# A change to a kernel

A Trainium2 kernel in raw Bass. Each change is traced through the code before it is run; then its result is given, and at the end why.

## The inputs

From the reference program:

~~~python
D_MODEL = 1024
BATCH = 1
SEQ = 128
DEPTH = 1
DEC_BATCH = 1
DEC_SEQ = 256
PAST_LEN = 128
GRID_W = 64
EPS = 1e-6
GLA_HEADS = 4
GLA_DK = 64
GLA_DV = 128
GLA_GATE_RANK = 16
GLA_GATE_NORM = 16.0
GLA_CHUNK = 32
GLA_KEY_W = GLA_HEADS * GLA_DK
GLA_VAL_W = GLA_HEADS * GLA_DV
MLA_HEADS = 4
Q_LORA = 256
KV_LORA = 128
NOPE_DIM = 64
ROPE_DIM = 32
V_DIM = 128
QK_DIM = NOPE_DIM + ROPE_DIM
MLA_OUT_W = MLA_HEADS * V_DIM
ROPE_THETA = 10000.0
ATTN_BLOCK = 128
MIX_W = GLA_VAL_W + MLA_OUT_W
IN_WIDTHS = (GLA_KEY_W, GLA_KEY_W, GLA_VAL_W, GLA_VAL_W, GLA_GATE_RANK, GLA_GATE_RANK, Q_LORA, KV_LORA, ROPE_DIM)
D_IN = sum(IN_WIDTHS)
N_EXPERTS = 64
TOP_K = 8
N_GROUPS = 8
TOPK_GROUPS = 4
D_EXPERT = 256
ROUTED_SCALE = 2.5
MOE_BLOCK = 128
kernel_name = 'hybrid_gla_mla_moe_diffusion_step'
~~~

The reference program's inputs, by name, type and shape:

~~~text
x_prompt: float32 [1, 128, 1024]
x_sample: float32 [1, 256, 1024]
c: float32 [1, 1024]
state_gla_fwd: float32 [1, 1, 4, 64, 128]
state_gla_bwd: float32 [1, 1, 4, 64, 128]
cache_mla_ckv: float32 [1, 1, 128, 128]
cache_mla_krope: float32 [1, 1, 128, 32]
c_ctx: float32 [1024]
w_ada: float32 [1, 1024, 6144]
b_ada: float32 [1, 6144]
g_norm1: float32 [1, 1024]
g_norm2: float32 [1, 1024]
w_in: float32 [1, 1024, 1984]
w_gk_fwd: float32 [1, 16, 256]
b_gk_fwd: float32 [1, 256]
w_gk_bwd: float32 [1, 16, 256]
b_gk_bwd: float32 [1, 256]
g_gla_out: float32 [1, 128]
g_q_lora: float32 [1, 256]
w_uq: float32 [1, 256, 384]
g_kv_lora: float32 [1, 128]
w_ukv: float32 [1, 128, 768]
g_qk_q: float32 [1, 96]
g_qk_k: float32 [1, 96]
w_out: float32 [1, 1024, 1024]
w_router: float32 [1, 1024, 64]
b_router: float32 [1, 64]
w_exp_gate: float32 [1, 64, 1024, 256]
w_exp_up: float32 [1, 64, 1024, 256]
w_exp_down: float32 [1, 64, 256, 1024]
w_sh_gate: float32 [1, 1024, 256]
w_sh_up: float32 [1, 1024, 256]
w_sh_down: float32 [1, 256, 1024]
~~~

## The kernel

This version passes the check below. Parts that the changes do not touch are left out, as marked.

~~~python
from contextlib import ExitStack
import numpy as np
import concourse.bass as bass
from concourse import mybir
F32 = mybir.dt.float32
F32R = mybir.dt.float32r
BF16 = mybir.dt.bfloat16
I32 = mybir.dt.int32
ALU = mybir.AluOpType
ACT = mybir.ActivationFunctionType
AX = mybir.AxisListType
P = 128
D = 1024
NC = D // P
NT = 3
TOK = NT * P
# ... lines 17 to 21 left out
NE, NG, TOPG, TOPK, DE = 64, 8, 4, 8, 256
# ... lines 23 to 26 left out
SLOT = 64
QTR = 32
QPU = P // QTR
PAIR = 2 * P
WIDE = 13
PINNED = (0, 1)
FREE = NE - len(PINNED)
NMAIN = NE // 2
NOVER = 56
NUNIT = NMAIN + NOVER // 2
UNITS = NUNIT + 2
NJOB = NE + NOVER
QMAIN, QOVER = NMAIN * QPU, 2 * NOVER
GCOL = 2 * QPU + 2
def shape_constants():
    i = np.arange(P)
    ident = np.eye(P, dtype=np.float32)
    before = (i[:, None] <= i[None, :]).astype(np.float32)
    after = (i[:, None] >= i[None, :]).astype(np.float32)
    strict = (i[:, None] < i[None, :]).astype(np.float32)
    half = ROPE // 4
# ... lines 48 to 56 left out
    earlier = np.broadcast_to((np.arange(NG)[None, :] < np.arange(NG)[:, None]).reshape(1, NG * NG), (P, NG * NG))
    over = np.broadcast_to(np.arange(NOVER).astype(np.float32), (P, NOVER))
    percol = np.arange(P)[:, None]
    last = 2 * NE * TOK
# ... lines 61 to 63 left out
    slots = np.where(np.isin(i, PINNED), SLOT + QTR, SLOT)[:, None]
    unit, quarter = np.arange(NMAIN)[:, None], np.arange(QPU)[None, :]
    wide = (unit > 0) & (unit <= WIDE)
    first = quarter < np.where(wide, 3, 2)
# ... lines 68 to 70 left out
    turned = np.array([0, 2, 1, 0])[None, :]
    within = np.where(wide, turned, quarter % 2).reshape(1, -1)
    qoff = np.broadcast_to(QTR * np.concatenate([within, (np.arange(QOVER) % 2)[None]], 1), (P, QMAIN + QOVER))
    step = np.broadcast_to(SLOT * np.arange(TOK // SLOT), (P, TOK // SLOT))
    four = np.broadcast_to(4 * np.arange(NOVER // 4), (P, NOVER // 4))
    token = np.broadcast_to((TOK - np.arange(TOK)).astype(np.float32), (P, TOK))
    mine = (i[:, None] // QTR == (np.arange(2 * QPU) % QPU)[None, :]).astype(np.float32)
    number = TOK - i[:, None] - P * np.arange(NT)[None, :]
# ... lines 79 to 103 left out
def build(nc, A, O):
    ctx = ExitStack()
    with ctx:
        base = (nc.sbuf_base + 63) // 64 * 64
        def at(name, off, shape, dt=F32):
            return nc.alloc_sbuf_tensor_at(name, shape, dt, offset=base + int(off * KB))
        def sem(name):
            return ctx.enter_context(nc.semaphore(name))
# ... lines 112 to 160 left out
        ident, strict, ones = (keep[:, k * P:(k + 1) * P] for k in range(3))
        slotrow = keep[:, 3 * P:3 * P + PAIR]
# ... lines 163 to 205 left out
        ps = ctx.enter_context(nc.psum_tensor("ps", [P, 8, 512], F32))
# ... lines 207 to 212 left out
        S = {n: sem(n) for n in names}
# ... lines 214 to 224 left out
        xg = at("xg", 10, [P, 2, D])
        slot_row = at("slot_row", 18, [P, 2], I32)
# ... lines 227 to 234 left out
        posq = at("posq", 5.5, [P, NT, UNITS * QPU])
        jobs = at("jobs", 9.5, [1, NJOB + 2], I32)
        gmov = at("gmov", 182, [P, NT, UNITS, GCOL], F32R)
# ... lines 238 to 242 left out
        raw_dn[1].append([w[:] for w in split_dn])
        yhigh = at("yhigh", 124, [P, 2, D], F32R)
        ylow = at("ylow", 132, [P, 2, D], F32R)
        xs = at("xs", 62, [P, NC, PAIR])
        ys = at("ys", 70, [P, 2, D], F32R)
# ... lines 248 to 256 stand in the diff
            o += CW[n][1]
        def lc(n):
            return late[:, LCW[n][0]:LCW[n][0] + LCW[n][1]]
        token, mine, number = lc("token"), lc("mine"), lc("number")
        gt2 = at("gt2", 22, [P, 2, D])
        h2_dram = nc.dram_tensor("h2_spill", [TOK, D], F32, kind="Internal").ap()
# ... lines 263 to 274 left out
        score, select, weight, picked = (rtile(NT, NE) for _ in range(4))
# ... lines 276 to 280 left out
        posp = rtile(NT, NE)
        ncol = rtile(2)
        rank, wide, narrow, cap, excess, ntile, base, end, pcount = (rtile(1) for _ in range(9))
        kcmp, ownm = rtile(NE), rtile(QMAIN)
        cmpc = rtile(TOK // SLOT)
        owner, owner2, offs = rtile(NOVER), rtile(NOVER), rtile(NOVER)
        poT, gaT = rtile(NT, P), rtile(NT, P)
        pcmp = rtile(NOVER // 4)
        slots = sm(4)
        gtok, gslot = slots[:, 0:2], slots[:, 2:4]
        next_slots = sm(4)
        gtmp = sm(2, 2 * QPU)
        maskb = rtb[:, 0:3 * NE].rearrange("p (t e) -> p t e", e=NE)
        strictb, onesb = rtb[:, 3 * NE:3 * NE + P], rtb[:, 3 * NE + P:3 * NE + 2 * P]
        slotsb, countb = rtb[:, 3 * NE + 2 * P:4 * NE + 2 * P], rtb[:, 4 * NE + 2 * P:]
        ss3, v3, r3, t3 = sm(NT), sm(NT), sm(NT), sm(NT)
        ssa, va = sm(1), sm(1)
# ... lines 298 to 304 stand in the diff
        gu_in = [sem(f"gu_in{k}") for k in range(2)]
        dn_in = [sem(f"dn_in{k}") for k in range(2)]
        block = ctx.enter_context(nc.Block())
        lat = [(0, 0), (1, 1), (1, 2)]
# ... lines 309 to 317 left out
        freed_no, freed_all = {}, 0
# ... lines 319 to 324 left out
        wo = [f"wo{t}{n}" for t in range(NT) for n in range(2)] + [f"sg{t}" for t in range(NT)]
        wo_no = {n: k for k, n in enumerate(wo)}
        hr = [f"{n}{t}{x}" for t in range(NT) for n, x in (("h", 0), ("h", 1), ("r", ""))] \
            + [f"sa{t}" for t in range(NT)] + [f"sd{t}{n}" for t in range(NT) for n in range(2)]
        hr_no = {n: k for k, n in enumerate(hr)}
        NADA = 16
        def mbank(n, w=512):
            return ps[:, 5 + misc_no[n] % 3, 0:w]
        def pbank(n, w=512):
            return ps[:, proj_no[n] % 4, 0:w]
# ... lines 335 to 341 stand in the diff
        last_order = [(n, t) for n in range(2) for t in (1, 2, 0)]
        last_bank = (4, 5, 6, 7, 0, 3)
        scale_order = [(n, s) for n in range(2) for s in (1, 0)]
        @block.sync
        def _(sp):
# ... lines 347 to 412 left out
            sp.wait_ge(S["misc_done"], misc_no["pv2"] + 1)
            sp.dma_start(x1[:, 1:3, :], A["x_sample"][0].rearrange("(t p) d -> p t d", p=P)).then_inc(S["x1_in"], 16)
            sp.wait_ge(S["misc_done"], misc_no["o2"] + 1)
# ... lines 416 to 419 left out
            def load_gu(half, experts, js=(0, 1)):
                for j in js:
                    e = experts[j]
                    sp.dma_start(raw_gu[half][j][:, 0], gate_of(e)).then_inc(gu_in[half], 16)
                    sp.dma_start(raw_gu[half][j][:, 1], up_of(e)).then_inc(gu_in[half], 16)
            def load_dn(half, experts):
                for j, e in enumerate(experts):
                    if half and j:
                        for f in range(2):
                            sp.dma_start(split_dn[f][:], down_of(e)[:, f]).then_inc(dn_in[half], 8 * 2)
                    else:
                        sp.dma_start(whole_dn[half][j][:], down_of(e)).then_inc(dn_in[half], 16)
# ... lines 432 to 437 left out
            def experts_of(unit, js=(0, 1)):
                return [sp.value_load(jobs[0:1, bass.ds(unit * 2 + j, 1)] if not isinstance(unit, int)
                                      else jobs[0:1, unit * 2 + j:unit * 2 + j + 1], min_val=0, max_val=NE - 1) for j in js]
            sp.dma_start(w_shgu[:, 0], rows_pc(A["w_sh_gate"][0], DE)).then_inc(S["shgu_in"], 16)
            sp.dma_start(w_shgu[:, 1], rows_pc(A["w_sh_up"][0], DE)).then_inc(S["shgu_in"], 16)
            sp.dma_start(late[:], A["c_late"]).then_inc(S["late_in"], 16)
            sp.dma_start(whole_dn[0][0][:], down_of(PINNED[0])).then_inc(dn_in[0], 16)
            for t in range(NT):
                if t == 2:
                    sp.wait_ge(S["wo_done"], wo_no["wo21"] + 1)
                    load_gu(0, PINNED)
                    sp.dma_start(whole_dn[0][1][:], down_of(PINNED[1])).then_inc(dn_in[0], 16)
                sp.wait_ge(S["h2_ready"], t + 1)
                sp.dma_start(h2_dram[t * P:(t + 1) * P], h2[:, t]).then_inc(S["h2_out"], 16)
            sp.dma_start(w_shd[:], A["w_sh_down"][0].rearrange("(p c) n -> p c n", c=2)).then_inc(S["shd_in"], 16)
            sp.wait_ge(S["jobs_ready"], 1)
            second = experts_of(1, (0,))
            load_gu(1, second, (0,))
            second += experts_of(1, (1,))
            load_dn(1, second)
# ... lines 458 to 466 stand in the diff
                    sp.wait_ge(S["up_done"], u + 1)
                    load_gu(half, experts)
                    sp.wait_ge(S["y_done"], 2 * u + 4)
                    load_dn(half, experts)
# ... lines 471 to 477 left out
        def _(pe):
            def mm(out, l, r, first, last):
                return nc.tensor.matmul(out, l, r, start=first, stop=last)
            def open_misc(n):
                k = misc_no[n]
                if k >= 3:
                    if misc[k - 3] in act_misc:
                        pe.wait_ge(S["misc_act"], act_misc.index(misc[k - 3]) + 1)
                    else:
                        pe.wait_ge(S["misc_sb"], freed_no[misc[k - 3]])
                return mbank(n)
# ... lines 489 to 559 left out
            first, second = range(NC // 2), range(NC // 2, NC)
# ... lines 561 to 771 left out
            def shared_up(t, cs=range(NC)):
                if cs[0] == 0:
                    pe.wait_ge(S["shgu_in"], 32)
                    pe.wait_ge(S["wo_sb"], wo_no[f"sg{t}"] - 2)
                o = wbank(f"sg{t}")
                for c in cs:
                    last = mm(o, h2T[:, c, t * P:(t + 1) * P], w_shgu[:, :, c, :], c == 0, c == NC - 1)
                if cs[-1] == NC - 1:
                    last.then_inc(S["wo_done"], 1)
            def shared_turn(t):
                pe.wait_ge(S["sh_a_ready"], t + 1)
                o = open_hr(f"sa{t}")
                for f in range(2):
                    last = nc.tensor.transpose(o[:, f * P:(f + 1) * P], sh_a[t][:, f::2], ident)
                last.then_inc(S["hr_done"], 1)
            def shared_down(t):
                pe.wait_ge(S["shd_in"], 16)
                pe.wait_ge(S["hr_sb"], hr_no[f"sa{t}"] + 1)
                for n in range(2):
                    o = open_hr(f"sd{t}{n}")
                    for f in range(2):
                        last = mm(o, sh_aT[t][:, f, :], w_shd[:, f, n * 512:(n + 1) * 512], f == 0, f == 1)
                    last.then_inc(S["hr_done"], 1)
# ... lines 795 to 817 left out
            out_half(2, 1, range(2, NC))
            shared_up(0, range(6))
            h2_t(2)
            shared_up(0, range(6, NC))
# ... lines 822 to 828 stand in the diff
                last.then_inc(S["gates_done"], 1)
            pe.wait_ge(S["mask_ready"], 1)
            pe.wait_ge(S["late_in"], 16)
            o = open_misc("pos")
# ... lines 833 to 835 left out
            last.then_inc(S["misc_done"], 1)
# ... lines 837 to 842 left out
            mm(o[0:NE, NE:NE + 2], lc("minus")[0:1], ident[0:1, 0:2], False, True).then_inc(S["misc_done"], 1)
# ... lines 844 to 846 left out
            mm(o[0:1, 0:NE].rearrange("p (u j) -> p u j", j=2), lc("percol")[0:NE],
               ownm[0:NE].rearrange("e (u q) -> e u q", q=QPU)[:, :, 0::QPU - 1], True, True).then_inc(S["misc_done"], 1)
            pe.wait_ge(S["misc_sb"], freed_no["pos"])
            for n, z in (("tabP", posp), ("tabG", weight)):
                o = open_misc(n)
                if n == "tabG":
                    pe.wait_ge(S["weight_ready"], NT)
# ... lines 854 to 861 stand in the diff
                for t in range(NT):
                    last = mm(o[:, t * QMAIN:(t + 1) * QMAIN], z[0:NE, t, :], ownm[0:NE], True, True)
                last.then_inc(S["misc_done"], 1)
            pe.wait_ge(S["cnt_sb"], 1)
            o = open_misc("start")
# ... lines 867 to 895 stand in the diff
            def up(p, half, wide):
                u = 2 * p + half
                pe.wait_ge(gu_in[half], 64 * p + 64)
                pe.wait_ge(S["gated"], u + 1)
                for c in range(NC):
                    if c == 0:
                        pe.wait_ge(S["xs_act"], 2 * p + half + 1)
                    if c == 4:
                        pe.wait_ge(S["xs_dve"], 2 * p + half + 1)
                    for a, b, j in columns(wide):
                        last = mm(ps[a:b, 0, :], xs[:, c, half * P + a:half * P + b], raw_gu[half][j][:, :, c, :], c == 0, c == NC - 1)
                last.then_inc(S["up_done"], 1)
            def turn(p, half, more):
                u = 2 * p + half
                pe.wait_ge(S["gated"], u + 2)
                pe.wait_ge(S["ast_ready"], u + 1)
                if half == 1:
                    pe.wait_ge(S["next_ready"], p + 2 if more else p + 1)
                for f in range(2):
                    last = nc.tensor.transpose(ps[:, 3, f * P:(f + 1) * P], act_a[:, f::2], ident)
                last.then_inc(S["turned"], 1)
            def down(p, half, wide):
# ... lines 918 to 921 left out
                pe.wait_ge(S["yl_done"], 2 * u + 2)
                for n in range(2):
# ... lines 924 to 926 left out
                    last.then_inc(S["y_done"], 1)
            def scatter(p, half, ks):
                i = 2 * p + half
                pe.wait_ge(S["place_ready"], i + 1)
                pe.wait_ge(S["yl_done"], 2 * i + 2)
                for k in ks:
                    if half or k > 3:
                        pe.wait_ge(S["acc_done"], 6 * i + k - 3)
                    elif k == 2:
                        pe.wait_ge(S["xs_act"], 2 * p + 2)
                    elif k == 3:
                        pe.wait_ge(S["xs_dve"], 2 * p + 2)
                    t, n = k // 2, k % 2
                    for z in range(2):
                        last = mm(ps[:, 4 + (6 * half + k) % 4, :], place[:, 1 - half, t * P:(t + 1) * P],
                                  ys[:, z, n * 512:(n + 1) * 512], z == 0, z == 1)
                    last.then_inc(S["scat_done"], 1)
            def scaled(k, unit, opens):
                n, t = last_order[k]
                h = slice(n * 512, (n + 1) * 512)
                if opens:
# ... lines 948 to 967 stand in the diff
            gate_slots(2)
            pe.wait_ge(S["hr_sb"], len(hr))
            down(0, 0, False)
            up(0, 1, True)
            scatter(0, 1, range(3))
            turn(0, 1, True)
            scatter(0, 1, range(3, 6))
            for half in range(2):
                pe.wait_ge(xg_in[half], 32)
                for n in range(2):
                    pe.wait_ge(S["acc_done"], 9 + 2 * half + n)
# ... lines 979 to 981 left out
            n_pairs = pe.value_load(jobs[0:1, NJOB:NJOB + 1], min_val=NMAIN // 2, max_val=NUNIT // 2)
            final = pe.value_load(jobs[0:1, NJOB + 1:NJOB + 2], min_val=NMAIN // 2 - 1, max_val=NUNIT // 2 - 1)
            def pair(p, wide, more=True):
# ... lines 985 to 988 left out
                if more:
                    pe.wait_ge(S["pick_ready"], p + 2)
# ... lines 991 to 997 left out
                if more:
                    for half in range(2):
                        pe.wait_ge(xg_in[half], 16 * p + 32)
                        for n in range(2):
                            pe.wait_ge(S["acc_done"], 12 * p + 9 + 2 * half + n)
# ... lines 1003 to 1030 left out
        def _(act):
            chain = [0]
            def own(i):
                chain[0] += 1
                i.then_inc(S["act_chain"], 1)
                act.wait_ge(S["act_chain"], chain[0])
# ... lines 1037 to 1131 left out
            def h2_take(t):
                for n in range(1 if t == 2 else 2):
                    act.wait_ge(S["hr_done"], hr_no[f"h{t}{n}"] + 1)
                    nc.scalar.copy(h2T[:, 4 * n:4 * n + 4, t * P:(t + 1) * P],
                                   hbank(f"h{t}{n}").rearrange("p (c j) -> p c j", c=4)).then_inc(S["hr_sb"], 1)
            def scores_take(t):
                act.wait_ge(S["hr_done"], hr_no[f"r{t}"] + 1)
                nc.scalar.activation(score[:, t, :], hbank(f"r{t}", NE), ACT.Exp, scale=-1.0).then_inc(S["score_ready"], 1)
                act.wait_ge(S["score_ready"], t + 1)
                act.sem_inc(S["hr_sb"], 1)
            def shared_silu(t):
                if t:
                    act.wait_ge(S["sh_a_ready"], t)
                act.wait_ge(S["wo_done"], wo_no[f"sg{t}"] + 1)
                nc.scalar.activation(sh_sil[:], wbank(f"sg{t}")[:, 0:DE], ACT.Silu).then_inc(S["sh_sil_ready"], 1)
            def shared_turned(t):
                act.wait_ge(S["hr_done"], hr_no[f"sa{t}"] + 1)
                nc.scalar.copy(sh_aT[t][:].rearrange("p f j -> p (f j)"), hbank(f"sa{t}", 2 * P)).then_inc(S["hr_sb"], 1)
            def shared_out(t):
                act.wait_ge(S["h2_out"], 16 * NT)
                for n in range(2):
                    act.wait_ge(S["hr_done"], hr_no[f"sd{t}{n}"] + 1)
                    nc.scalar.copy(acc[:, t, n * 512:(n + 1) * 512], hbank(f"sd{t}{n}")).then_inc(S["hr_sb"], 1)
# ... lines 1155 to 1162 left out
            act.wait_ge(S["hr_sb"], hr_no["h20"] + 1)
            act.wait_ge(S["h21_taken"], 1)
            act.sem_inc(S["hr_sb"], 1)
            scores_take(2)
            shared_silu(0)
            shared_silu(1)
# ... lines 1169 to 1176 stand in the diff
                act.wait_ge(S["gated"], u + 1)
                nc.scalar.activation(sil[:], ps[:, 0, 0:DE], ACT.Silu).then_inc(S["silu_done"], 1)
            def take_turned(p, half):
                u = 2 * p + half
                act.wait_ge(S["turned"], u + 2)
                act.wait_ge(S["y_done"], 2 * u + 2)
                nc.scalar.copy(ast[:].rearrange("p f s -> p (f s)"), ps[:, 3, 0:2 * P]).then_inc(S["ast_ready"], 1)
            def high_y(p, half):
                u = 2 * p + half
                act.wait_ge(S["scat_done"], 6 * u + 6)
                for n in range(2):
                    act.wait_ge(S["y_done"], 2 * u + n + 3)
                    nc.scalar.copy(ys[:, 0, n * 512:(n + 1) * 512], ps[:, 1 + n, :]).then_inc(S["yh_done"], 1)
            def tokens(p, half):
                act.wait_ge(S["xt_done"], 4 * p + 2 * half + 1)
                nc.scalar.copy(xs[:, 0:4, half * P:(half + 1) * P], ps[:, 4 + 2 * half, :].rearrange("p (c s) -> p c s", c=4))\
# ... lines 1193 to 1202 stand in the diff
            take_turned(0, 1)
            act.wait_ge(S["up_done"], 2)
            tokens(1, 0)
            tokens(1, 1)
            high_y(0, 1)
            act.wait_ge(S["shared_done"], 1)
            n_pairs = act.value_load(jobs[0:1, NJOB:NJOB + 1], min_val=NMAIN // 2, max_val=NUNIT // 2)
            final = act.value_load(jobs[0:1, NJOB + 1:NJOB + 2], min_val=NMAIN // 2 - 1, max_val=NUNIT // 2 - 1)
            with act.Fori(1, final) as p:
# ... lines 1212 to 1216 left out
                act.wait_ge(S["up_done"], 2 * p + 2)
# ... lines 1218 to 1229 left out
        def _(dve):
            V = nc.vector
            chain = [0]
            def own(i):
                chain[0] += 1
                i.then_inc(S["dve_chain"], 1)
                dve.wait_ge(S["dve_chain"], chain[0])
# ... lines 1237 to 1244 left out
            def take(n):
                dve.wait_ge(S["misc_done"], misc_no[n] + 1)
                return mbank(n)
            def freed(i):
                i.then_inc(S["misc_sb"], 1)
# ... lines 1250 to 1273 left out
            for h in range(2):
# ... lines 1275 to 1278 left out
                turned = ps[:, 5 if h else 3, 16 * h:16 * h + 16].rearrange("p (c j s) -> p c j s", j=2, s=2)
# ... lines 1280 to 1491 left out
                    V.tensor_tensor(xtmp[:, h], wbank(f"wo{t}{n}"), gt1[:, s, h], ALU.mult).then_inc(S["wo_sb"], 1)
# ... lines 1493 to 1514 left out
                    V.scalar_tensor_tensor(h2[:, t], h2[:, t], r, add2[:, s], ALU.mult, ALU.add).then_inc(S["h2_ready"], 1)
                    return
                own(V.scalar_tensor_tensor(h2[:, t], x1[:, t], r, mul2[s][:], ALU.mult, ALU.mult))
                V.tensor_tensor(h2[:, t], h2[:, t], add2[:, s], ALU.add).then_inc(S["h2_ready"], 1)
# ... lines 1519 to 1546 left out
                own(V.tensor_tensor(tie, tie, tc("earlier").unsqueeze(1).to_broadcast([P, n, NG * NG]), ALU.mult))
# ... lines 1548 to 1566 left out
            def weights(a, b):
# ... lines 1568 to 1573 left out
                V.scalar_tensor_tensor(weight[:, a:b], weight[:, a:b], SCALE_OUT,
                                       wsum[:, a:b].unsqueeze(2).to_broadcast([P, n, NE]), ALU.mult, ALU.mult).then_inc(S["weight_ready"], 1)
# ... lines 1576 to 1583 left out
            residual(2, (0,))
            route(1, 2)
            residual(2, (1,))
            norm2(2)
            weights(1, 2)
# ... lines 1589 to 1594 stand in the diff
                V.tensor_tensor(sh_a[t][:], wbank(f"sg{t}")[:, DE:], sh_sil[:], ALU.mult).then_inc(S["wo_sb"], 1)
                dve.wait_ge(S["wo_sb"], wo_no[f"sg{t}"] + 1)
                dve.sem_inc(S["sh_a_ready"], 1)
            i = take("pos")
            freed(V.scalar_tensor_tensor(posp, i[:, 0:NT * NE].rearrange("p (t e) -> p t e", t=NT), 1.0, picked, ALU.add, ALU.mult))
            i = take("key")
            own(V.tensor_copy(ncol[0:NE], i[0:NE, NE:NE + 2]))
            freed(V.tensor_scalar(kcmp[0:NE], i[0:NE, 0:NE], ncol[0:NE, 0:1], None, ALU.is_gt))
            dve.wait_ge(S["misc_sb"], freed_no["key"])
            own(V.tensor_reduce(rank[0:NE], kcmp[0:NE], AX.X, ALU.add))
            V.tensor_scalar(ownm[0:NE], lc("rankof")[0:NE], rank[0:NE], None, ALU.is_equal).then_inc(S["ownm_ready"], 1)
            weights(2, NT)
            i = take("tabR")
# ... lines 1608 to 1618 stand in the diff
            own(V.tensor_tensor(excess[0:NE], ncol[0:NE, 1:2], cap[0:NE], ALU.subtract))
            own(V.tensor_scalar(cmpc[0:NE], lc("step")[0:NE], excess[0:NE], None, ALU.is_lt))
            V.tensor_reduce(ntile[0:NE], cmpc[0:NE], AX.X, ALU.add).then_inc(S["cnt_sb"], 1)
# ... lines 1622 to 1636 stand in the diff
                V.tensor_tensor(pick[:].rearrange("p t (j s) -> p t j s", s=QTR),
                                slotrow.rearrange("p (j s) -> p j s", s=QTR).unsqueeze(1).to_broadcast([P, NT, 2 * QPU, QTR]),
                                cols_.unsqueeze(3).to_broadcast([P, NT, 2 * QPU, QTR]), ALU.is_equal).then_inc(S["pick_ready"], 1)
            def gate_slots(p, bank=3):
                dve.wait_ge(S["gates_done"], p + 1)
                o = ps[:, bank, PAIR:PAIR + 2 * GCOL].rearrange("p (k g) -> p k g", k=2)
                V.tensor_scalar(slot_row[:].unsqueeze(2), o[:, :, 2 * QPU:2 * QPU + 1], -1.0, float(TOK), ALU.mult, ALU.add).then_inc(S["row_ready"], 1)
                V.tensor_copy(next_slots[:, 0:2].unsqueeze(2), o[:, :, 2 * QPU:2 * QPU + 1])
                V.tensor_tensor(gtmp, o[:, :, 0:2 * QPU], mine.unsqueeze(1).to_broadcast([P, 2, 2 * QPU]), ALU.mult).then_inc(S["gtmp_ready"], 1)
# ... lines 1646 to 1653 stand in the diff
            dve.wait_ge(S["misc_sb"], freed_no["start"])
            ov = lc("over")[0:NE]
            own(V.tensor_tensor(end[0:NE], base[0:NE], ntile[0:NE], ALU.add))
            own(V.tensor_scalar(owner[0:NE], ov, base[0:NE], None, ALU.is_ge))
            own(V.tensor_scalar(owner2[0:NE], ov, end[0:NE], None, ALU.is_lt))
# ... lines 1659 to 1664 stand in the diff
            dve.wait_ge(S["misc_sb"], freed_no["overR"])
            own(V.tensor_reduce(pcount[0:1], pcmp[0:1], AX.X, ALU.add))
            own(V.tensor_scalar(jobs[0:1, NJOB:NJOB + 1], pcount[0:1], float(NMAIN // 2), None, ALU.add))
            own(V.tensor_scalar(jobs[0:1, NJOB + 1:NJOB + 2], pcount[0:1], float(NMAIN // 2 - 1), None, ALU.add))
            i = take("overJ")
            V.memset(posq[:, :, QMAIN + QOVER:], -1.0)
            freed(V.scalar_tensor_tensor(posq[:, :, QMAIN:QMAIN + QOVER], i[:, 0:NT * QOVER].rearrange("p (t j) -> p t j", t=NT), -1.0,
                                         off[:, :, QMAIN:].to_broadcast([P, NT, QOVER]), ALU.add, ALU.subtract))
            V.memset(gmov[:, :, NUNIT:, :].bitcast(F32), 0.0)
            gates(take("overK"), NMAIN, NUNIT)
            dve.wait_ge(S["misc_sb"], freed_no["overK"])
# ... lines 1676 to 1697 stand in the diff
                    dve.wait_ge(S["yh_done"], 2 * u + n + 1)
                    h = slice(n * 512, (n + 1) * 512)
                    V.tensor_tensor(ys[:, 1, h], ps[:, 1 + n, :], ys[:].bitcast(F32)[:, 0, h], ALU.subtract).then_inc(S["yl_done"], 1)
            def add_scattered(p, half):
                i = 2 * p + half
                for k in range(6):
# ... lines 1704 to 1720 stand in the diff
            gated(0, 1)
            dve.wait_ge(S["hr_sb"], len(hr))
            add_scattered(0, 1)
            dve.wait_ge(S["up_done"], 2)
            tokens(1, 0)
            tokens(1, 1)
# ... lines 1727 to 1729 left out
            n_pairs = dve.value_load(jobs[0:1, NJOB:NJOB + 1], min_val=NMAIN // 2, max_val=NUNIT // 2)
            final = dve.value_load(jobs[0:1, NJOB + 1:NJOB + 2], min_val=NMAIN // 2 - 1, max_val=NUNIT // 2 - 1)
            def scaled_y(p, half):
                u = 2 * p + half
                dve.wait_ge(S["scat_done"], 6 * u + 6)
                for n in range(2):
                    dve.wait_ge(S["y_done"], 2 * u + n + 3)
# ... lines 1737 to 1741 left out
                    if half == 0:
                        dve.wait_ge(S["scaled_sb"], 2 * n + 2)
                        dve.sem_inc(S["yl_done"], 1)
                    else:
                        last.then_inc(S["yl_done"], 1)
                if half == 0:
                    for k, (n, s) in enumerate(scale_order):
                        h = slice(n * 512, (n + 1) * 512)
                        dve.wait_ge(S["high_sb"], k + 1)
                        V.tensor_tensor(ylow[:, s, h], yscaled[:, s, h], yhigh[:].bitcast(F32)[:, s, h], ALU.subtract).then_inc(S["low_sb"], 1)
# ... lines 1752 to 1754 left out
            with dve.Fori(1, final) as p:
                dve.wait_ge(S["gates_done"], p + 1)
# ... lines 1757 to 1764 left out
                dve.wait_ge(S["up_done"], 2 * p + 2)
# ... lines 1766 to 1770 left out
            with dve.Fori(final, n_pairs) as p:
# ... lines 1772 to 1775 left out
                dve.wait_ge(S["acc_done"], 12 * p + 6)
# ... lines 1777 to 1783 left out
                for k, (n, t) in enumerate(last_order):
                    dve.wait_ge(S["scat_done"], 12 * p + 13 + k)
                    h = slice(n * 512, (n + 1) * 512)
                    V.tensor_tensor(x1[:, t, h], x1[:, t, h], ps[:, last_bank[k], :], ALU.add).then_inc(S["y_ready"], 1)
        @block.gpsimd
        def _(pool):
            G = nc.gpsimd
            pool.wait_ge(S["ada1_used"], 2 * NC)
            G.memset(modrow[:], 0.0).then_inc(S["modrow_zero"], 1)
# ... lines 1793 to 1802 left out
            pool.sem_inc(S["krope_ready"], 1)
            pool.wait_ge(S["qe_ready"], 1)
            G.memset(stateP[:], 0.0).then_inc(S["zero_ready"], 1)
            for t in range(NT):
                pool.wait_ge(S["proj_sb"], proj_no[f"g{t}"] + 1)
                gw = g_sb[:, t, :].rearrange("p (h w) -> p h w", h=GH)
                G.tensor_tensor(gw, gw, row("g_gla_out").unsqueeze(1).to_broadcast([P, GH, GDV]), ALU.mult)\
                    .then_inc(S["mix_ready"], 1)
            def gather(p):
                pool.wait_ge(S["row_ready"], p + 1)
                pool.sem_inc(S["row_taken"], 1)
                for half in range(2):
# ... lines 1815 to 1825 stand in the diff
                pool.wait_ge(S["xt_done"], 4 * p + 4)
                gather(p + 1)
_OUTS = [("y_prompt", (1, P, D)), ("y_sample", (1, 2 * P, D)), ("new_fwd", (1, 1, GH, GDK, GDV)),
         ("new_bwd", (1, 1, GH, GDK, GDV)), ("new_ckv", (1, 1, P, KL)), ("new_krope", (1, 1, P, ROPE))]
# ... lines 1830 to 1862 left out
~~~

## The check

Each version is built for the chip and then run in the instruction-level simulator with its race detector on. The run must end, and the outputs must be finite and agree with the reference within bounds. A version can fail by a data race, a semaphore race, a deadlock, NaN or inf, wrong values, a read of memory that it has not written, or a refusal by the build. The simulator fills memory that was never written with NaN and refuses most reads of bytes that still belong to an earlier tile.

## Change 1, to the kernel above

~~~diff
--- before.py
+++ after.py
@@ -248,9 +248,10 @@
         yscaled = at("yscaled", 70, [P, 2, D])
         pick = at("pick", 190, [P, NT, PAIR], F32R)
         place = at("place", 193, [P, 2, TOK], F32R)
-        act_a = at("act_a", 196, [P, DE])
-        ast = at("ast", 197, [P, 2, P])
-        sil = at("sil", 198, [P, DE])
+        first_pick = at("first_pick", 193, [P, NT, P], F32R)
+        act_a = at("act_a", 172, [P, DE])
+        ast = at("ast", 173, [P, 2, P])
+        sil = at("sil", 122, [P, DE])
         LCW, o = {}, 0
         for n in LATE:
             LCW[n] = (o, CW[n][1])
@@ -298,7 +299,7 @@
         names2 = ("x1_in w_router_in shgu_in shd_in late_in x1_ready sq_done h2_ready "
                  "score_ready mask_ready cnt_sb ownm_ready owner_ready jobs_ready tables_ready sh_sil_ready sh_a_ready "
                  "begun weight_ready h21_taken x1_half sq_half xm_ready h2_out row_ready row_taken xt_done next_ready shared_done gt2_in scaled_sb high_sb low_sb z_ready y_ready y_out "
-                 "pick_ready gtmp_ready xs_act xs_dve gates_done slots_done place_ready up_done silu_done gated "
+                 "first_pick first_gates first_row pick_ready gtmp_ready xs_act xs_dve gates_done slots_done place_ready up_done silu_done gated "
                  "turned ast_ready y_done yh_done yl_done scat_done acc_done").split()
         S.update({n: sem(n) for n in names2})
         xg_in = [sem(f"xg_in{k}") for k in range(2)]
@@ -335,7 +336,7 @@
         def wbank(n):
             return ps[:, (4, 2, 3)[wo_no[n] % 3], :]
         def hbank(n, w=512):
-            if n[0:3] in ("sd1", "sd2"):
+            if n[0:2] == "sd":
                 return ps[:, 1 + int(n[3]), 0:w]
             return ps[:, hr_no[n] % 2, 0:w]
         combos = [(0, 0), (1, 0), (0, 1), (1, 2)]
@@ -458,9 +459,15 @@
             sp.wait_ge(S["wo_done"], wo_no["sg2"] + 1)
             sp.wait_ge(S["begun"], 1)
             load_gu(1, second, (1,))
+            for half in range(2):
+                experts = experts_of(half + 2)
+                sp.wait_ge(S["up_done"], half + 1)
+                load_gu(half, experts)
+                sp.wait_ge(S["y_done"], 2 * half + 4)
+                load_dn(half, experts)
             sp.wait_ge(S["tables_ready"], 1)
             n_pairs = sp.value_load(jobs[0:1, NJOB:NJOB + 1], min_val=NMAIN // 2, max_val=NUNIT // 2)
-            with sp.Fori(0, n_pairs - 1) as p:
+            with sp.Fori(1, n_pairs - 1) as p:
                 for half in range(2):
                     u = 2 * p + half
                     experts = experts_of(u + 2)
@@ -822,7 +829,7 @@
             router(2)
             shared_up(1, range(6))
             def gate_slots(first, bank=3):
-                for k in range(2):
+                for k in range(first == 0, 2) if isinstance(first, int) else range(2):
                     for t in range(NT):
                         g = gmov[:, t, first + k, :] if isinstance(first, int) else gmov[:, t, bass.ds(first + k, 1), :].rearrange("p a b -> p (a b)")
                         last = mm(ps[:, bank, PAIR + k * GCOL:PAIR + (k + 1) * GCOL], pick[:, t, k * P:(k + 1) * P], g, t == 0, t == NT - 1)
@@ -854,8 +861,12 @@
                 for t in range(NT):
                     last = nc.tensor.transpose(o[0:NE, t * P:(t + 1) * P], z[:, t, :], ident)
                 last.then_inc(S["misc_done"], 1)
+            pe.wait_ge(S["first_pick"], 1)
+            for t in range(NT):
+                last = mm(ps[:, 1, PAIR:PAIR + GCOL], first_pick[:, t, :], gmov[:, t, 0, :], t == 0, t == NT - 1)
+            last.then_inc(S["first_gates"], 1)
+            shared_up(2, range(3))
             shared_turn(0)
-            shared_up(2, range(3))
             pe.wait_ge(S["misc_sb"], freed_no["tabG"])
             for n, z in (("tabJ", poT), ("tabK", gaT)):
                 o = open_misc(n)
@@ -867,29 +878,29 @@
             mm(o[0:NE, 0:1], strict[0:NE, 0:NE], ntile[0:NE], True, True).then_inc(S["misc_done"], 1)
             shared_up(2, range(3, NC))
             pe.wait_ge(S["pick_ready"], 1)
-            gate_slots(0, 2)
+            gate_slots(0, 1)
             shared_turn(1)
-            shared_turn(2)
-            shared_down(0)
-            pe.wait_ge(S["owner_ready"], 1)
-            o = open_misc("overR")
-            mm(o[0:1, 0:NOVER], lc("percol")[0:NE], owner[0:NE], True, True)
-            mm(o[0:1, NOVER:NOVER + 1], ntile[0:NE], ones[0:NE, 0:1], True, True).then_inc(S["misc_done"], 1)
-            halves = owner[0:NE].unsqueeze(2).to_broadcast([NE, NOVER, 2])
-            o = open_misc("overJ")
-            for t in range(NT):
-                w = o[:, t * QOVER:(t + 1) * QOVER].rearrange("p (j h) -> p j h", h=2)
-                mm(w, poT[0:NE, t, :], halves, True, False)
-                last = mm(w, ones[0:NE], offs[0:NE].unsqueeze(2).to_broadcast([NE, NOVER, 2]), False, True)
-            last.then_inc(S["misc_done"], 1)
-            o = open_misc("overK")
-            for t in range(NT):
-                w = o[:, t * QOVER:(t + 1) * QOVER].rearrange("p (j h) -> p j h", h=2)
-                last = mm(w, gaT[0:NE, t, :], halves, True, True)
-            last.then_inc(S["misc_done"], 1)
-            def tokens_t(half, n):
+            def over_tables():
+                pe.wait_ge(S["owner_ready"], 1)
+                o = open_misc("overR")
+                mm(o[0:1, 0:NOVER], lc("percol")[0:NE], owner[0:NE], True, True)
+                mm(o[0:1, NOVER:NOVER + 1], ntile[0:NE], ones[0:NE, 0:1], True, True).then_inc(S["misc_done"], 1)
+                halves = owner[0:NE].unsqueeze(2).to_broadcast([NE, NOVER, 2])
+                o = open_misc("overJ")
+                for t in range(NT):
+                    w = o[:, t * QOVER:(t + 1) * QOVER].rearrange("p (j h) -> p j h", h=2)
+                    mm(w, poT[0:NE, t, :], halves, True, False)
+                    last = mm(w, ones[0:NE], offs[0:NE].unsqueeze(2).to_broadcast([NE, NOVER, 2]), False, True)
+                last.then_inc(S["misc_done"], 1)
+                o = open_misc("overK")
+                for t in range(NT):
+                    w = o[:, t * QOVER:(t + 1) * QOVER].rearrange("p (j h) -> p j h", h=2)
+                    last = mm(w, gaT[0:NE, t, :], halves, True, True)
+                last.then_inc(S["misc_done"], 1)
+            def tokens_t(half, n, first=False):
+                bank = 2 if first and n else 4 + 2 * half + n
                 for c in range(4):
-                    last = nc.tensor.transpose(ps[:, 4 + 2 * half + n, c * P:(c + 1) * P], xg[:, half, 4 * n + c::NC], ident)
+                    last = nc.tensor.transpose(ps[:, bank, c * P:(c + 1) * P], xg[:, half, 4 * n + c::NC], ident)
                 last.then_inc(S["xt_done"], 1)
             def columns(wide):
                 return ((0, 32, 0), (32, 64, 0), (64, 96, 0 if wide else 1), (96, P, 1))
@@ -948,20 +959,26 @@
                     mm(ps[:, last_bank[k], :], place[:, unit, t * P:(t + 1) * P], yhigh[:, min(t, 1), h], True, False)
                     return mm(ps[:, last_bank[k], :], place[:, unit, t * P:(t + 1) * P], ylow[:, min(t, 1), h], False, False)
                 return mm(ps[:, last_bank[k], :], place[:, unit, t * P:(t + 1) * P].bitcast(F32), yscaled[:, min(t, 1), h], False, True)
-            pe.wait_ge(S["wo_sb"], len(wo))
-            pe.wait_ge(S["misc_sb"], freed_all)
             pe.sem_inc(S["turned"], 1)
             pe.sem_inc(S["y_done"], 2)
             pe.sem_inc(S["scat_done"], 6)
-            for half in range(2):
-                pe.wait_ge(xg_in[half], 16)
-                for n in range(2):
-                    tokens_t(half, n)
-            pe.wait_ge(S["hr_sb"], hr_no["sd01"] + 1)
+            pe.wait_ge(S["wo_sb"], wo_no["sg1"] + 1)
+            pe.wait_ge(xg_in[0], 16)
+            for n in range(2):
+                tokens_t(0, n, True)
+            pe.wait_ge(S["hr_sb"], hr_no["sa1"] + 1)
+            up(0, 0, False)
+            shared_turn(2)
+            pe.wait_ge(S["hr_sb"], hr_no["sa2"] + 1)
             pe.wait_ge(S["next_ready"], 1)
-            up(0, 0, False)
+            shared_down(0)
+            turn(0, 0, True)
+            over_tables()
             shared_down(1)
-            turn(0, 0, True)
+            pe.wait_ge(S["misc_sb"], freed_all)
+            pe.wait_ge(xg_in[1], 16)
+            for n in range(2):
+                tokens_t(1, n)
             shared_down(2)
             pe.wait_ge(S["pick_ready"], 2)
             pe.wait_ge(S["ast_ready"], 2)
@@ -1169,8 +1186,6 @@
             shared_turned(0)
             shared_silu(2)
             shared_turned(1)
-            shared_turned(2)
-            shared_out(0)
             def silu(p, half):
                 u = 2 * p + half
                 act.wait_ge(S["up_done"], u + 1)
@@ -1193,10 +1208,12 @@
                     .then_inc(S["xs_act"], 1)
             act.sem_inc(S["ast_ready"], 1)
             tokens(0, 0)
+            silu(0, 0)
+            shared_turned(2)
+            shared_out(0)
+            take_turned(0, 0)
+            shared_out(1)
             tokens(0, 1)
-            silu(0, 0)
-            shared_out(1)
-            take_turned(0, 0)
             shared_out(2)
             high_y(0, 0)
             silu(0, 1)
@@ -1589,6 +1606,8 @@
             dve.wait_ge(S["hr_done"], hr_no["h21"] + 1)
             V.tensor_copy(h2T[:, 4:8, 2 * P:3 * P], hbank("h21").rearrange("p (c j) -> p c j", c=4)).then_inc(S["h21_taken"], 1)
             dve.wait_ge(S["late_in"], 16)
+            V.memset(gmov[:, :, 0:NUNIT, 2 * QPU + 1:].bitcast(F32), 0.0)
+            V.tensor_copy(gmov[:, :, 0:NUNIT, 2 * QPU:2 * QPU + 1], number.unsqueeze(2).unsqueeze(3).to_broadcast([P, NT, NUNIT, 1]))
             route(2, NT)
             def shared_act(t):
                 dve.wait_ge(S["sh_sil_ready"], t + 1)
@@ -1608,11 +1627,31 @@
             freed(V.tensor_copy(jobs[0:1, 0:NE], i[0:1, 0:NE]))
             dve.wait_ge(S["misc_sb"], freed_no["tabR"])
             dve.sem_inc(S["jobs_ready"], 1)
-            shared_act(0)
+            off = lc("qoff").unsqueeze(1)
+            dve.wait_ge(S["weight_ready"], NT)
+            pinned_gate = weight[:, :, 0:2].unsqueeze(3).to_broadcast([P, NT, 2, QPU // 2])
+            high_, low_ = (gmov[:, :, 0, k * QPU:(k + 1) * QPU].rearrange("p t (e q) -> p t e q", e=2) for k in range(2))
+            V.tensor_copy(high_, pinned_gate)
+            for e in PINNED:
+                quarters = slice(e * QPU // 2, (e + 1) * QPU // 2)
+                last = V.scalar_tensor_tensor(posq[:, :, quarters], posp[:, :, e:e + 1].to_broadcast([P, NT, QPU // 2]), -1.0,
+                                              off[:, :, quarters].to_broadcast([P, NT, QPU // 2]), ALU.add, ALU.subtract)
+            own(last)
+            V.tensor_tensor(low_, pinned_gate, high_.bitcast(F32), ALU.subtract)
+            V.tensor_tensor(first_pick[:].rearrange("p t (j s) -> p t j s", s=QTR),
+                            slotrow[:, 0:P].rearrange("p (j s) -> p j s", s=QTR).unsqueeze(1).to_broadcast([P, NT, QPU, QTR]),
+                            posq[:, :, 0:QPU].unsqueeze(3).to_broadcast([P, NT, QPU, QTR]), ALU.is_equal).then_inc(S["first_pick"], 1)
             i = take("tabP")
             freed(V.tensor_copy(poT[0:NE].rearrange("p t j -> p (t j)"), i[0:NE, 0:TOK]))
+            dve.wait_ge(S["first_gates"], 1)
+            o = ps[:, 1, PAIR:PAIR + GCOL]
+            V.tensor_scalar(slot_row[:, 0:1], o[:, 2 * QPU:2 * QPU + 1], -1.0, float(TOK), ALU.mult, ALU.add).then_inc(S["first_row"], 1)
+            V.tensor_copy(next_slots[:, 0:1], o[:, 2 * QPU:2 * QPU + 1])
+            own(V.tensor_tensor(gtmp[:, 0, :], o[:, 0:2 * QPU], mine, ALU.mult))
+            V.tensor_reduce(next_slots[:, 2:3], gtmp[:, 0, :], AX.X, ALU.add)
             i = take("tabG")
             freed(V.tensor_copy(gaT[0:NE].rearrange("p t j -> p (t j)"), i[0:NE, 0:TOK]))
+            shared_act(0)
             V.tensor_scalar(wide[0:NE], rank[0:NE], float(WIDE), float(QTR), ALU.is_lt, ALU.mult)
             own(V.tensor_scalar(narrow[0:NE], rank[0:NE], float(FREE - WIDE), float(QTR), ALU.is_ge, ALU.mult))
             own(V.scalar_tensor_tensor(cap[0:NE], wide[0:NE], lc("slots")[0:NE], narrow[0:NE], ALU.add, ALU.subtract))
@@ -1622,15 +1661,14 @@
             dve.wait_ge(S["cnt_sb"], 1)
             shared_act(1)
             i = take("tabJ")
-            off = lc("qoff").unsqueeze(1)
-            freed(V.scalar_tensor_tensor(posq[:, :, 0:QMAIN], i[:, 0:NT * QMAIN].rearrange("p (t j) -> p t j", t=NT), -1.0,
-                                         off[:, :, 0:QMAIN].to_broadcast([P, NT, QMAIN]), ALU.add, ALU.subtract))
+            freed(V.scalar_tensor_tensor(posq[:, :, QPU:QMAIN], i[:, 0:NT * QMAIN].rearrange("p (t j) -> p t j", t=NT)[:, :, QPU:], -1.0,
+                                         off[:, :, QPU:QMAIN].to_broadcast([P, NT, QMAIN - QPU]), ALU.add, ALU.subtract))
             def gates(i, a, b):
                 i = i[:, 0:NT * (b - a) * QPU].rearrange("p (t u j) -> p t u j", t=NT, j=QPU)
+                if a == 0:
+                    a, i = 1, i[:, :, 1:]
                 own(V.tensor_copy(gmov[:, :, a:b, 0:QPU], i))
                 freed(V.tensor_tensor(gmov[:, :, a:b, QPU:2 * QPU], i, gmov[:].bitcast(F32)[:, :, a:b, 0:QPU], ALU.subtract))
-            V.memset(gmov[:, :, 0:NUNIT, 2 * QPU + 1:].bitcast(F32), 0.0)
-            V.tensor_copy(gmov[:, :, 0:NUNIT, 2 * QPU:2 * QPU + 1], number.unsqueeze(2).unsqueeze(3).to_broadcast([P, NT, NUNIT, 1]))
             gates(take("tabK"), 0, NMAIN)
             def picks(p):
                 cols_ = posq[:, :, bass.ds(p * 2 * QPU, 2 * QPU)] if not isinstance(p, int) else posq[:, :, p * 2 * QPU:(p + 1) * 2 * QPU]
@@ -1646,8 +1684,16 @@
                 dve.wait_ge(S["gtmp_ready"], p + 1)
                 V.tensor_reduce(next_slots[:, 2:4], gtmp, AX.X, ALU.add).then_inc(S["next_ready"], 1)
             dve.wait_ge(S["misc_sb"], freed_no["tabK"])
-            picks(0)
-            gate_slots(0, 2)
+            V.tensor_tensor(pick[:, :, P:].rearrange("p t (j s) -> p t j s", s=QTR),
+                            slotrow[:, P:].rearrange("p (j s) -> p j s", s=QTR).unsqueeze(1).to_broadcast([P, NT, QPU, QTR]),
+                            posq[:, :, QPU:2 * QPU].unsqueeze(3).to_broadcast([P, NT, QPU, QTR]), ALU.is_equal).then_inc(S["pick_ready"], 1)
+            dve.wait_ge(S["gates_done"], 1)
+            o = ps[:, 1, PAIR + GCOL:PAIR + 2 * GCOL]
+            V.tensor_scalar(slot_row[:, 1:2], o[:, 2 * QPU:2 * QPU + 1], -1.0, float(TOK), ALU.mult, ALU.add).then_inc(S["row_ready"], 1)
+            V.tensor_copy(next_slots[:, 1:2], o[:, 2 * QPU:2 * QPU + 1])
+            V.tensor_tensor(gtmp[:, 1, :], o[:, 0:2 * QPU], mine, ALU.mult).then_inc(S["gtmp_ready"], 1)
+            dve.wait_ge(S["gtmp_ready"], 1)
+            V.tensor_reduce(next_slots[:, 3:4], gtmp[:, 1, :], AX.X, ALU.add).then_inc(S["next_ready"], 1)
             shared_act(2)
             i = take("start")
             freed(V.tensor_copy(base[0:NE], i[0:NE, 0:1]))
@@ -1659,6 +1705,30 @@
             own(V.tensor_tensor(owner[0:NE], owner[0:NE], owner2[0:NE], ALU.mult))
             own(V.tensor_scalar(offs[0:NE], ov, base[0:NE], -float(SLOT), ALU.subtract, ALU.mult))
             V.scalar_tensor_tensor(offs[0:NE], offs[0:NE], cap[0:NE], owner[0:NE], ALU.subtract, ALU.mult).then_inc(S["owner_ready"], 1)
+            def take_slots(p):
+                dve.wait_ge(S["next_ready"], p + 1)
+                V.tensor_copy(slots, next_slots).then_inc(S["slots_done"], 1)
+                dve.wait_ge(S["slots_done"], p + 1)
+            def places(k):
+                V.tensor_scalar(place[:, k, :], token, gtok[:, k:k + 1], None, ALU.is_equal).then_inc(S["place_ready"], 1)
+            def tokens(p, half, bank=None):
+                dve.wait_ge(S["xt_done"], 4 * p + 2 * half + 2)
+                V.tensor_copy(xs[:, 4:8, half * P:(half + 1) * P], ps[:, bank or 5 + 2 * half, :].rearrange("p (c s) -> p c s", c=4))\
+                    .then_inc(S["xs_dve"], 1)
+            def gated(p, half):
+                u = 2 * p + half
+                dve.wait_ge(S["silu_done"], u + 1)
+                dve.wait_ge(S["turned"], u + 1)
+                V.scalar_tensor_tensor(act_a[:], ps[:, 0, DE:2 * DE], gslot[:, half:half + 1], sil[:], ALU.mult, ALU.mult)\
+                    .then_inc(S["gated"], 1)
+            dve.sem_inc(S["gated"], 1)
+            take_slots(0)
+            tokens(0, 0, 2)
+            dve.sem_inc(S["place_ready"], 1)
+            places(0)
+            dve.sem_inc(S["yl_done"], 2)
+            dve.sem_inc(S["acc_done"], 6)
+            gated(0, 0)
             i = take("overR")
             own(V.tensor_copy(jobs[0:1, NE:NJOB], i[0:1, 0:NOVER]))
             freed(V.tensor_scalar(pcmp[0:1], lc("four")[0:1], i[0:1, NOVER:NOVER + 1], None, ALU.is_lt))
@@ -1676,22 +1746,6 @@
             dve.sem_inc(S["tables_ready"], 1)
             dve.wait_ge(S["misc_sb"], freed_all)
             dve.sem_inc(S["shared_done"], 1)
-            def take_slots(p):
-                dve.wait_ge(S["next_ready"], p + 1)
-                V.tensor_copy(slots, next_slots).then_inc(S["slots_done"], 1)
-                dve.wait_ge(S["slots_done"], p + 1)
-            def places(k):
-                V.tensor_scalar(place[:, k, :], token, gtok[:, k:k + 1], None, ALU.is_equal).then_inc(S["place_ready"], 1)
-            def tokens(p, half):
-                dve.wait_ge(S["xt_done"], 4 * p + 2 * half + 2)
-                V.tensor_copy(xs[:, 4:8, half * P:(half + 1) * P], ps[:, 5 + 2 * half, :].rearrange("p (c s) -> p c s", c=4))\
-                    .then_inc(S["xs_dve"], 1)
-            def gated(p, half):
-                u = 2 * p + half
-                dve.wait_ge(S["silu_done"], u + 1)
-                dve.wait_ge(S["turned"], u + 1)
-                V.scalar_tensor_tensor(act_a[:], ps[:, 0, DE:2 * DE], gslot[:, half:half + 1], sil[:], ALU.mult, ALU.mult)\
-                    .then_inc(S["gated"], 1)
             def low_y(p, half):
                 u = 2 * p + half
                 for n in range(2):
@@ -1704,17 +1758,8 @@
                     dve.wait_ge(S["scat_done"], 6 * i + k + 1)
                     a = acc[:, k // 2, k % 2 * 512:(k % 2 + 1) * 512]
                     V.tensor_tensor(a, a, ps[:, 4 + (6 * half + k) % 4, :], ALU.add).then_inc(S["acc_done"], 1)
-            dve.sem_inc(S["gated"], 1)
-            tokens(0, 0)
+            picks(1)
             tokens(0, 1)
-            take_slots(0)
-            dve.sem_inc(S["place_ready"], 1)
-            places(0)
-            dve.sem_inc(S["yl_done"], 2)
-            dve.sem_inc(S["acc_done"], 6)
-            dve.wait_ge(S["gates_done"], 1)
-            picks(1)
-            gated(0, 0)
             gate_slots(1)
             places(1)
             low_y(0, 0)
@@ -1815,11 +1860,18 @@
                     G.indirect_dma_start(xg[:, half], None, h2_dram, bass.IndirectOffsetOnAxis(ap=slot_row[:, half:half + 1], axis=0),
                                          bounds_check=TOK - 1, oob_is_err=False)\
                         .then_inc(xg_in[half], 16)
-            pool.wait_ge(S["h2_out"], 16 * NT)
+            pool.wait_ge(S["h2_ready"], 1)
             G.memset(xg[:], 0.0).then_inc(S["pool_chain"], 1)
             pool.wait_ge(S["pool_chain"], NT + 5)
-            gather(0)
+            pool.wait_ge(S["h2_out"], 16 * NT)
+            pool.wait_ge(S["first_row"], 1)
+            G.indirect_dma_start(xg[:, 0], None, h2_dram, bass.IndirectOffsetOnAxis(ap=slot_row[:, 0:1], axis=0),
+                                 bounds_check=TOK - 1, oob_is_err=False).then_inc(xg_in[0], 16)
             pool.sem_inc(S["begun"], 1)
+            pool.wait_ge(S["row_ready"], 1)
+            pool.sem_inc(S["row_taken"], 1)
+            G.indirect_dma_start(xg[:, 1], None, h2_dram, bass.IndirectOffsetOnAxis(ap=slot_row[:, 1:2], axis=0),
+                                 bounds_check=TOK - 1, oob_is_err=False).then_inc(xg_in[1], 16)
             pool.wait_ge(S["tables_ready"], 1)
             final = pool.value_load(jobs[0:1, NJOB + 1:NJOB + 2], min_val=NMAIN // 2 - 1, max_val=NUNIT // 2 - 1)
             with pool.Fori(0, final) as p:
~~~

### Trace

1. The diff, in order.
 - `first_pick` is placed at 193 KB. `act_a` moves to 172, `ast` to 173 and `sil` to 122.
 - Three semaphores are new: `first_pick`, `first_gates`, `first_row`.
 - `hbank` sends all "sd" tiles to banks 1 and 2.
 - SP peels the first pair, and its loop starts at 1.
 - PE `gate_slots(0, ...)` runs only k = 1 and uses bank 1. A separate first matmul also writes bank 1.
 - `over_tables` becomes a function issued later. The tokens of half 0 use banks 4 and 2.
 - ACT reorders `silu(0, 0)`, `shared_turned(2)`, `shared_out` and `tokens(0, 1)`.
 - DVE fills the pinned unit 0 early, hoists `gmov` columns 8 and 9, delays `shared_act(0)` and moves `take_slots`, `tokens` and `gated` earlier.
 - Pool zeroes `xg` after `h2_ready` 1 and splits the first gather.

2. SBUF aliasing. `first_pick` is 3*128*4 = 1536 B, so it covers 193 to 194.5 KB, which is exactly `place[:, 0, :]`. Does `places(0)` overwrite it under PE? DVE waits `first_gates` 1 before continuing, and `places(0)` is later on DVE. Closed. `act_a`, `ast` and `sil` take 1 KiB each; `sil` ends at 123, below `yhigh` at 124. The earlier owners of 122, 172, 182 and 10 to 18 KB are in lines left out, so nothing is settled there.

3. Unit 0 data. Columns 0 to 7 of `gmov[:, :, 0]` come from `high_` and `low_`, column 8 from `number`, column 9 from the memset. Does `gates(take("tabK"), 0, NMAIN)` touch unit 0 again? It sets `a = 1` and slices `i[:, :, 1:]`, 31 units on both sides. `posq` columns 0:4 are written from `posp` by the same formula as `tabJ` (add -1, subtract `off`), for experts 0 and 1 in quarters 0:2 and 2:4. `own(last)` precedes the reads of `high_` and `posq`. The shapes [P, 3, 2, 2] agree. Closed.

4. Slots. `next_slots` columns 0 and 2 come from the first gates, columns 1 and 3 from the second, and `next_ready` 1 is raised by the last reduce. `slot_row[:, 1:2]` is written while the first gather reads column 0: different bytes. `gate_slots(1)` rewrites `slot_row` after `tokens(0, 1)`, which waits `xt_done` 4, hence both `xg_in`, hence both gathers. Closed.

5. Counts and cycles.
 - PE raises `turned` 1, `y_done` 2 and `scat_done` 6 before the tokens.
 - `up(0, 0)` needs `gated` 1, `xs_act` 1 and `xs_dve` 1. DVE raises `gated` after `owner_ready` and then runs `tokens(0, 0, 2)`; ACT runs `tokens(0, 0)`.
 - `gated(0, 0)` gives `gated` 2, which `turn(0, 0)` needs.
 - `over_tables` comes after that turn, and DVE takes `overR` after `gated(0, 0)`. No cycle.
 - ACT: `silu(0, 0)`, `shared_turned(2)`, `shared_out(0)`, `take_turned(0, 0)`. PE: up, turn 2, down 0, turn(0, 0). The orders agree.
 - SP waits `up_done` 1, `y_done` 4, `up_done` 2, `y_done` 6, the loop's old values at p = 0. No deadlock appears.

6. Bank 2. `tokens_t(0, 1, True)` writes it after `wo_sb` at `sg1`. `sd01` follows `up(0, 0)`, which waited `xs_dve` 1, so DVE has read the tokens. Bank 0: `up(0, 0)` waits `hr_sb` at `sa1`. Bank 3: `turn(0, 0)` follows `shared_turn(2)`, whose `sh_a_ready` 3 means `sg2` has been read. Banks 6 and 7: `tokens_t(1, n)` follows `freed_all`. All closed.

7. Bank 1, first use. `hr_no` of `h21` is 7, `sa0` 9, `sa1` 10, `sa2` 11, so `sa0` and `sa2` lie in bank 1. The first gates write columns 256:266 after DVE took `h21`. Does `shared_turn(0)` write bank 1 while DVE reads these gates? It waits `sh_a_ready` 1, from `shared_act(0)`, which DVE issues after `own(V.tensor_tensor(gtmp[:, 0, :], ...))`. Closed.

8. Bank 1, second use. `shared_turn(0)` writes columns 0:256, and ACT's `shared_turned(0)` copies `hbank("sa0", 2 * P)` out of bank 1. PE then issues `tabJ`, `tabK`, `start`, the rest of `shared_up(2)`, `pe.wait_ge(S["pick_ready"], 1)` and `gate_slots(0, 1)`, writing columns 266:276 of the same bank on all partitions. Does `pick_ready` 1 imply that the ACT copy is finished?
 - DVE raises it after `shared_act(1)`, `tabJ` and `tabK`.
 - `shared_act(1)` waits `sh_sil_ready` 2, from `shared_silu(1)`.
 - ACT's order is `shared_silu(0)`, `shared_silu(1)`, `shared_turned(0)`, `shared_silu(2)`. The third silu would cover the copy, but DVE's `shared_act(2)` comes after `gates_done` 1.
 - The `misc_sb`, `cnt_sb` and `first_pick` waits are all DVE's.
 - The copy's own increment, `hr_sb`, is first waited on a printed line at `sa1` + 1, after `gate_slots`. `shared_turn(1)` with its `open_hr` also comes after.
 So nothing printed orders the ACT read of bank 1 before the PE write to bank 1.

9. Does a different column matter? The Trainium skill's PSUM page says any two different engines in one bank and quadrant at once collide, even at disjoint columns, and that the guard should be by bank and quadrant. The old call used bank 2, whose `sg1` readers were both covered by `shared_act(1)` before `pick_ready`. The kernel also puts `ast_ready` 2 before `gate_slots(1)` in bank 3, where the turned half shares the bank, which is the wait that bank 1 now lacks. In practice the copy probably finishes many DVE instructions earlier, so a detector that sees only actual overlap would stay silent.

10. Pool. The memset of `xg` now needs only `h2_ready` 1; whether 10 to 18 KB is idle by then is in lines left out. The gather still waits `pool_chain` and `h2_out` 48. `begun` is raised after the first gather is issued; SP's later load still follows `h2_out`.

11. Weighing. Values, counts and deadlocks close on printed lines. The remaining fault is the unordered pair in bank 1, `shared_turned(0)` on ACT against `gate_slots(0, 1)` on PE. It is certain as a missing order, though its overlap in time is unlikely. The unseen occupants of the moved buffers point the same way, towards a data race. The forecast is a race report, with a fair chance of a pass if only real overlap counts.

Verdict before the run: it fails with a data race (chance of passing: 42 in 100).

### Result

The version failed with a data race.

~~~text
PsumBankConflict: PSUM bank conflict (core 0): PE WRITE(ps) and the earlier Activation READ(ps) both use PSUM bank 1, partitions 0-31, and nothing orders them: the earlier instruction is Activation instruction #92 and engine PE is only synchronized with Activation instructions through #91.
Prior Instruction I-2729 : ACT TensorCopy wait:S[hr_done]>=10 out=[dt.float32@sh_aT0_121_set:[[256, 128], [1, 256]]] in=[dt.float32@ps_set+512:[[4096, 128], [1, 256]]]  update:S[hr_sb]++1
Current Instruction I-1433 :  PE Matmult wait:S[pick_ready]>=1 out=[dt.float32@ps_set+778:[[4096, 128], [1, 10]]] in=[dt.float32r@gmov_129_set+10:[[1860, 128], [1, 10]], dt.float32r@pick_145_set+128:[[768, 128], [1, 128]]] start_tensor_calc=True stop_tensor_calc=False tile_size=(128, 128) tile_position=(0, 0) 
~~~

## Trying a fix

Step 8 found this fault. The prior instruction, `ps_set+512` with `hr_done` >= 10, is ACT's `shared_turned(0)` copy; the current one, `ps_set+778` with `pick_ready` >= 1, is `gate_slots(0, 1)` at bank 1, column 266. PE must wait for `sa0` in `hr_sb` before that write.

~~~diff
--- before.py
+++ after.py
@@ -879,4 +879,5 @@
             shared_up(2, range(3, NC))
             pe.wait_ge(S["pick_ready"], 1)
+            pe.wait_ge(S["hr_sb"], hr_no["sa0"] + 1)
             gate_slots(0, 1)
             shared_turn(1)
~~~

The copy of `sa0` raises `hr_sb` to 10, so the wait orders that read before the bank 1 write. It cannot deadlock on printed lines: `shared_turn(0)` precedes it on PE, and the increment for `sa1` needs the later `shared_turn(1)`. Step 10's memory question and the hidden owners of the moved buffers and of `xs`, now filled earlier, remain as the main risk, so a pass is only somewhat more likely than a second race. Chance of passing: 62 in 100.

The patched version passed the check.

The run confirms that the added `hr_sb` wait orders ACT's `sa0` read before PE's bank 1 write, and that nothing else reported stood behind it; the patched version was not run on a chip. The patch cures the fault. It keeps the whole change and gives up the freedom of those gates to start before that copy ends. The forecast's worry about the moved buffers and `xs` was a guess at left-out lines.

## Why change 1 failed

The rule comes from the message and from the Trainium skill's PSUM page: two different engines that access one bank and quadrant at the same time collide, even at disjoint columns, so such accesses must be ordered. A chip overlapping the two would raise `PSUM_COLLISION` and could return wrong reads; no run here shows whether they overlap in time on a chip. In the original kernel the call used bank 2, whose `sg1` readers `shared_act(1)` covers.

The trace in hindsight. The forecast was right, and for the real cause. Steps 7 and 8 decided it and hold. Step 9 misnames a call: on PE, `ast_ready` 2 stands before `gate_slots(2)`, while `gate_slots(1)` is DVE's call for that pair. The result settles step 9's doubt whether a checker would need real overlap in time: it reports the missing order itself. The moved buffers in step 2 and the early `xg` memset in step 10 rested on left-out lines; the patched version keeps both and passes, which settles them for the simulator only. Step 11's use of those unseen occupants as support was a guess.

To carry over. When an engine's access moves to another PSUM bank, list every other engine that still reads or writes that bank in the same quadrants, disjoint columns included, and check that what the moved access waits on covers that engine's own last access there and not merely the instruction before it.
